# A change to a kernel

A Trainium2 kernel in raw Bass. Each change is traced through the code before it is run; then its result is given, and at the end why.

## The inputs

From the reference program:

~~~python
D_MODEL = 1024
BATCH = 1
SEQ = 1024
DEPTH = 1
DEC_BATCH = 8
DEC_SEQ = 4
PAST_LEN = 8192
PAGE_SIZE = 128
DN_HEADS = 4
DN_DK = 128
DN_DV = 128
DN_CONV = 4
DN_CHUNK = 64
GLA_HEADS = 4
GLA_DK = 64
GLA_DV = 128
GLA_GATE_RANK = 16
GLA_TAU = 16.0
GLA_CHUNK = 64
CONF_DIM = 512
CONF_WIDTH = 31
N_EXPERTS = 64
TOP_K = 8
N_GROUPS = 8
TOPK_GROUPS = 4
EXPERT_FF = 256
SHARED_FF = 256
ROUTE_SCALE = 2.5
MOE_BLOCK = 128
N_BRANCH = 3
BRANCH_DIM = 512
EPS = 1e-6
DN_QK = DN_HEADS * DN_DK
DN_V = DN_HEADS * DN_DV
DN_CONV_CH = 2 * DN_QK + DN_V
GLA_QK = GLA_HEADS * GLA_DK
GLA_V = GLA_HEADS * GLA_DV
IN_SIZES = (DN_CONV_CH, DN_V, DN_HEADS, DN_HEADS, GLA_QK, GLA_QK, GLA_V, GLA_V, GLA_GATE_RANK, 2 * CONF_DIM, N_BRANCH * D_MODEL)
IN_TOTAL = DN_CONV_CH + DN_V + 2 * DN_HEADS + 2 * GLA_QK + 2 * GLA_V + GLA_GATE_RANK + 2 * CONF_DIM + N_BRANCH * D_MODEL
kernel_name = "hybrid_deltanet_gla_conformer_moe_step"
F32 = jnp.float32
~~~

The reference program's inputs, by name, type and shape:

~~~text
x_prompt: float32 [1, 1024, 1024]
x_sample: float32 [8, 4, 1024]
state_delta: float32 [1, 8, 4, 128, 128]
state_delta_conv: float32 [1, 8, 3, 1536]
state_gla: float32 [1, 8, 4, 64, 128]
state_conv: float32 [1, 8, 30, 512]
c_prompt: float32 [1, 1024]
c_sample: float32 [8, 1024]
ada_w: float32 [1, 1024, 6144]
ada_b: float32 [1, 6144]
norm_mix_w: float32 [1, 1024]
w_in: float32 [1, 1024, 7704]
dn_conv_w: float32 [1, 4, 1536]
dn_A_log: float32 [1, 4]
dn_dt_bias: float32 [1, 4]
dn_norm_w: float32 [1, 128]
gla_gate_w: float32 [1, 16, 256]
gla_gate_b: float32 [1, 256]
gla_norm_w: float32 [1, 128]
conf_dw_w: float32 [1, 31, 512]
conf_dw_b: float32 [1, 512]
conf_ln_w: float32 [1, 512]
conf_ln_b: float32 [1, 512]
w_branch: float32 [1, 3, 512, 1024]
w_out: float32 [1, 1024, 1024]
norm_ffn_w: float32 [1, 1024]
router_w: float32 [1, 1024, 64]
router_bias: float32 [1, 64]
exp_w_gate: float32 [1, 64, 1024, 256]
exp_w_up: float32 [1, 64, 1024, 256]
exp_w_down: float32 [1, 64, 256, 1024]
sh_w_gate: float32 [1, 1024, 256]
sh_w_up: float32 [1, 1024, 256]
sh_w_down: float32 [1, 256, 1024]
final_norm_w: float32 [1024]
~~~

## The kernel

This version passes the check below. Parts that the changes do not touch are left out, as marked.

~~~python
from contextlib import ExitStack
import concourse.bass as bass
from concourse import mybir
F32 = mybir.dt.float32
ACT = mybir.ActivationFunctionType
ALU = mybir.AluOpType
AX = mybir.AxisListType
P = 128
D = 1024
KT = D // P
SEQ = 1024
SB, SL = 8, 4
NS = SB * SL
T = SEQ + NS
NCH = 3
CW = T // NCH
C = 128
NC = SEQ // C
H = 4
LEVELS = 7
DNK, DNC = 3, 12
GDK = 64
CFK, CFC = 30, 4
NSEQ = 1 + SB
# ... lines 25 to 27 left out
RB, RG, RT, RE = 0, 32, 64, 96
# ... lines 29 to 52 left out
        self.eng, self.sem, self.n, self.base = eng, sem, 0, 0
# ... lines 54 to 74 left out
def bcast(ap, *shape):
    return ap.to_broadcast([ap.shape[0], *shape])
# ... lines 77 to 86 left out
        self.oT = self.big[:, 0:12 * T].rearrange("p (a b) -> p a b", b=T)
        self.work = self.big[:, 12 * T:12 * T + WORK]
        self.hT = self.big[:, 12 * T + WORK:].rearrange("p (a b) -> p a b", b=T)
        self.ident = sb("ident", P)
# ... lines 91 to 94 left out
        self.inseq = sb("inseq", SB)
        self.carry = sb("carry", T)
        self.pick = sb("pick", 3 * H, P)
# ... lines 98 to 101 left out
        self.ps = ctx.enter_context(nc.psum_tensor("ps", [P, 8, 512], F32))
    def sem(self, name):
        self.sems.append(self.nc.alloc_semaphore(name))
        return self.sems[-1]
# ... lines 106 to 112 left out
def setup(k, first_loads):
    nc, a, ps = k.nc, k.a, k.ps
# ... lines 115 to 130 left out
    ident_done, dstep = k.sem("ident_done"), k.sem("setup_dve_step")
    PARTS = ((0, 4 * P, 7, 0), (4 * P, SEQ, 1, 0), (SEQ, T, 0, P))
    with nc.Block() as block:
# ... lines 134 to 158 left out
        def _(g):
            st = Steps(g, pool_step)
            g.memset(eps[:, :], EPS).then_inc(eps_ready, 1)
            st(g.memset(k.ident[:, :], 0.0))
            g.affine_select(out=k.ident[:, :], in_=k.ident[:, :], compare_op=ALU.not_equal, fill=1.0,
# ... lines 164 to 167 left out
            g.memset(k.inseq[:, :], 1.0)
# ... lines 169 to 172 left out
            g.affine_select(out=k.causal[:, :], in_=k.causal[:, :], compare_op=ALU.is_ge, fill=0.0,
                            base=0, pattern=[[1, C]], channel_multiplier=-1)
# ... lines 175 to 179 left out
            st(g.memset(k.carry[:, 0:SEQ:C], 0.0))
            g.memset(k.carry[:, SEQ:T:SL], 0.0)
            for l in range(LEVELS):
                s = 1 << l
                v = k.pair[:, l, :].rearrange("p (b h r) -> p b h r", h=2, r=s)[:, :, 1, :]
                g.affine_select(out=v, in_=v, compare_op=ALU.is_ge, fill=0.0, base=0,
                                pattern=[[-2 * s, C // (2 * s)], [0, s]], channel_multiplier=1)
            cs = k.causal_s[:, :].rearrange("p (b r) -> p b r", r=SL)
            g.affine_select(out=cs, in_=cs, compare_op=ALU.is_ge, fill=0.0, base=0,
                            pattern=[[SL, SB], [1, SL]], channel_multiplier=-1)
            g.affine_select(out=k.inseq[:, :], in_=k.inseq[:, :], compare_op=ALU.is_ge, fill=0.0, base=0,
                            pattern=[[-SL, SB]], channel_multiplier=1)
            st(g.tensor_copy(k.pair[:, LEVELS, :], k.ident[:, :]))
            for l in range(LEVELS):
                s = 1 << l
                v = k.pair[:, l, :].rearrange("p (b h r) -> p b h r", h=2, r=s)[:, :, 1, :]
                g.affine_select(out=v, in_=v, compare_op=ALU.is_ge, fill=0.0, base=s - 1,
                                pattern=[[2 * s, C // (2 * s)], [0, s]], channel_multiplier=-1)
            g.affine_select(out=cs, in_=cs, compare_op=ALU.is_ge, fill=0.0, base=0,
# ... lines 199 to 207 stand in the diff
        @block.scalar
        def _(act):
            act.wait_ge(c_loaded, 32)
            act.wait_ge(c_zeroed, 1)
            act.activation(csl[0:NSEQ, :], cin[0:NSEQ, :], ACT.Silu).then_inc(silu_done, 1)
            for t in range(NC + 1):
# ... lines 214 to 219 left out
                act.activation(k.xT[:, 4:8, t * P:t * P + n], ps[:, 3 + 2 * (t % 2), :].rearrange("p (k n) -> p k n", k=4)[:, :, 0:n],
                               ACT.Copy).then_inc(x_copied, 1)
            act.wait_ge(squared, NC + 1)
            act.wait_ge(eps_ready, 1)
            act.activation(rstd[:, :], rstd[:, :], ACT.Sqrt, scale=1.0 / D, bias=eps[:, :]).then_inc(rooted, 1)
            act.wait_ge(ada_used, KT)
            act.activation(k.mod_rows[:, :], ps[:, 6, :], ACT.Copy).then_inc(mod_copied, 1)
            act.wait_ge(normed, 2)
            act.wait_ge(mod_ready, 1)
            for j in range(5, KT):
                act.activation(k.hT[:, j, 0:SEQ], k.hT[:, j, 0:SEQ], ACT.Identity, scale=k.mod[:, KT + j, 0:1], bias=k.mod[:, j, 0:1])
        @block.tensor
        def _(pe):
            pe.wait_ge(ident_done, 1)
            pe.wait_ge(silu_done, 1)
            for j in range(KT):
                ins = pe.transpose(ps[:, 1, j * 32:(j + 1) * 32], csl[0:32, j * P:(j + 1) * P], k.ident[0:32, 0:32])
            ins.then_inc(c_turned, 1)
            for t in range(NC + 1):
# ... lines 239 to 243 left out
                for j in range(KT):
                    ins = pe.transpose(ps[:, 2 + 2 * (t % 2) + j // 4, (j % 4) * P:(j % 4) * P + n], xin[0:n, t, j * P:(j + 1) * P],
                                       k.ident[0:n, 0:n])
                ins.then_inc(x_turned, 1)
                if t == 3:
                    pe.wait_ge(prm_loaded, 160)
                    pe.transpose(ps[:, 0, 0:N_PRM], prm_in[0:N_PRM, :], k.ident[0:N_PRM, 0:N_PRM]).then_inc(p_turned, 1)
# ... lines 251 to 305 left out
        ins = pe.matmul(k.ps[32 * j:32 * j + 32, bank, :], k.cT[:, x, :], slot[:, j * 512:(j + 1) * 512],
                        start=(x == 0), stop=(x == KT - 1))
# ... lines 308 to 310 left out
        ins = pe.transpose(k.ps[:, bank, u * P:(u + 1) * P], k.mod_rows[:, u * P:(u + 1) * P], k.ident[:, :])
    return ins
def add_mod(k, v, g, bank, st):
    m = k.mod[:, 16 * g:16 * g + 16, :]
    ins = v.tensor_tensor(m.rearrange("p (j u) s -> p j u s", u=4),
                          k.ps[:, bank, :].rearrange("p (u j s) -> p j u s", u=4, j=4)[:, :, :, 0:NSEQ],
                          bcast(k.prm[:, 16 * g:16 * g + 16].rearrange("p (j u) -> p j u", u=4).unsqueeze(3), 4, 4, NSEQ), ALU.add)
# ... lines 318 to 320 left out
    scale = k.mod[:, (1 if g == 0 else 4) * KT:(2 if g == 0 else 5) * KT, :]
    c0 = PRM["norm_mix_w" if g == 0 else "norm_ffn_w"]
    return v.scalar_tensor_tensor(scale, scale, 1.0, bcast(k.prm[:, c0:c0 + KT].unsqueeze(2), KT, NSEQ), ALU.add, ALU.mult)
def delta_project(k):
    nc, a, ps = k.nc, k.a, k.ps
    w = Area(k.work[:, :])
    k.qkv = w.take(DNC, T)
    k.low = w.take(T)
    NT9 = NC + 1
    k.gcol, k.Gcol, k.eG, k.eLast, k.coef, k.kdec, k.inv_k, k.sum_q = (w.take(NT9, H) for _ in range(8))
# ... lines 331 to 340 left out
    before = spare.take(DNC, SB, DNK)
# ... lines 342 to 359 left out
    silu_done, dstep, astep = k.sem("qkv_silu_done"), k.sem("qkv_dve_step"), k.sem("qkv_act_step")
# ... lines 361 to 379 left out
    with nc.Block() as block:
# ... lines 381 to 401 left out
        def _(pe):
# ... lines 403 to 406 left out
            pe.transpose(ps[:, 7, 0:4 * DNC], taps_in, k.ident[64:64 + 4 * DNC, 64:64 + 4 * DNC]).then_inc(st_turned, 1)
# ... lines 408 to 481 left out
        def _(act):
            st = Steps(act, astep)
            act.sem_inc(silu_done, 2)
            act.activation(cin[:, 0, 0:DNK], k.ones[:, 0:DNK], ACT.Copy, scale=0.0).then_inc(emptied[0], 1)
# ... lines 486 to 490 left out
            act.activation(cin[:, 1, 0:DNK], k.ones[:, 0:DNK], ACT.Copy, scale=0.0).then_inc(emptied[1], 1)
# ... lines 492 to 497 left out
            def evacuate(i):
                for u in range(2):
# ... lines 500 to 503 left out
                    act.activation(cs[:, u, :, DNK:], ps[:, 3 * u + 2, CW - NS:CW].rearrange("p (s l) -> p s l", l=SL),
                                   ACT.Copy).then_inc(emptied[u], 1)
# ... lines 506 to 510 left out
            for i in range(NBK):
                evacuate(i)
                if i in mod_at:
# ... lines 514 to 516 left out
                    act.activation(k.mod_rows[:, :], ps[:, 7, :], ACT.Copy).then_inc(mod_copied, 1)
                silu(i)
            for b in range(NBK, NBQ):
                evacuate(b)
                if b == NBK:
# ... lines 522 to 524 left out
                    act.activation(k.kdec[:, :, :], k.kdec[:, :, :], ACT.Exp).then_inc(G_exp, 1)
                for x in range(4 * (b - NBK), 4 * (b - NBK) + 4):
# ... lines 527 to 530 left out
                    act.activation(sq[:, x % 4, :], k.qkv[:, x, :], ACT.Square).then_inc(squared, 1)
# ... lines 532 to 539 left out
        def _(v):
# ... lines 541 to 590 left out
            v.tensor_tensor(k.kdec[:, :, :], k.eLast[:, :, :], k.Gcol[:, :, :], ALU.subtract).then_inc(G_copied, 1)
# ... lines 592 to 612 left out
            v.tensor_tensor(k.kdec[:, :, :], k.kdec[:, :, :], k.coef[:, :, :], ALU.mult)
            v.wait_ge(tails_turned, 1)
            v.wait_ge(silu_done, 2 * NBQ + 2)
            v.tensor_copy(tails_rows[32:32 + SB * DNK, :].rearrange("p (b n) -> p b n", n=512), ps[0:SB * DNK, 3:6, :])\
             .then_inc(tails_copied, 1)
OUTS = [("y_prompt", (1, SEQ, D)), ("y_sample", (SB, SL, D)),
        ("prompt_state_delta", (1, 1, H, P, P)), ("prompt_state_delta_conv", (1, 1, DNK, DNC * P)),
# ... lines 620 to 625 stand in the diff
def delta_rule(k):
    nc, a, ps = k.nc, k.a, k.ps
    w = Area(k.work[:, k.work_after_qkv:])
    k.gla = k.xT
    lo, hi = Area(k.oT[:, 0:4, :].rearrange("p a b -> p (a b)")), Area(k.oT[:, 8:12, :].rearrange("p a b -> p (a b)"))
# ... lines 631 to 633 left out
    dec, am, XY = lo.take(H, C), lo.take(H, 2, C), lo.take(H, 2, C)
    P1, ke, kd = lo.take(H, C), lo.take(H, C), lo.take(H, C)
    vs, nwT = hi.take(H, C), hi.take(H, C)
    lv = [hi.take(H, C) for _ in range(2)]
    x, qe, eGr, S = hi.take(H, C), hi.take(H, C), hi.take(H, C), hi.take(H, C)
    bias, bias_s = lo.take(C), hi.take(NS)
    win = a["w_in"][0].rearrange("(k p) n -> p k n", p=P)
    LS = 2
    F0 = 6
    (rows_filled, prod_filled, turned_filled, first_filled, left_filled, level_filled, w_filled, x_filled, o_filled, s_filled) = (
        k.sem("dr_" + n + "_filled") for n in ("rows", "prod", "turned", "first", "left", "level", "w", "x", "o", "s"))
    (arg_done, dec_done, eg_done, prod_done, kv_done, level_ready, y0_done, x0_done, qe_done, left_done, level_done, w_done,
# ... lines 646 to 662 stand in the diff
        return (2 * NLV * i if i < NC else 2 * NLV * NC) + 2 * (l - 1) + p + 1
    def inverse_at(i, l, p):
        return 2 * (NLV - 1) * i + 2 * (l - 1) + p + 1
    def head_bank(p, lo_, hi_, n):
        return ps[0:n, 2 * p:2 * p + 2, lo_:hi_]
# ... lines 668 to 689 left out
    with nc.Block() as block:
        @block.sync
        def _(sp):
# ... lines 693 to 700 left out
            sp.wait_ge(qe_done, NC)
            for h in range(H):
                sp.dma_start(k.qkv[:, h, 0:SEQ].rearrange("p (b e) -> p b e", b=SB),
                             a["state_delta"][0, :, h].rearrange("b d e -> d b e")).then_inc(s0_loaded, 16)
            for f in range(GLA_TILES, GLA_TILES + 3):
                sp.wait_ge(fill_filled, NCH * (f - 2))
                load_tile(sp, f)
            sp.wait_ge(s_done, 2 * NC + 1)
# ... lines 709 to 715 stand in the diff
        @block.tensor
        def _(pe):
            fed = [0]
            def fill(to):
                while fed[0] < to:
                    u, j = divmod(fed[0], KT)
                    f, c = divmod(u, NCH)
# ... lines 723 to 732 left out
            for i in range(NC + 1):
                n, levels, cols = tokens(i)
                if i:
                    pe.wait_ge(o_done, 2 * i - 1)
# ... lines 737 to 741 left out
                for h in range(H):
                    pe.wait_ge(s_done, 2 * i + h // 2 if i else 1)
                    kT = k.qkv[:, H + h, cols]
                    pe.matmul(ps[0:n, h, 0:n], kT, k.qkv[:, h, cols], start=True, stop=True)
                    pe.matmul(ps[0:n, h, n:2 * n], kT, kT, start=True, stop=True).then_inc(prod_filled, 1)
                fill(filled_by[i, "products"])
                for p in (1, 0):
                    if p and i:
                        pe.wait_ge(o_done, 2 * i)
                    if p == 0:
                        pe.wait_ge(arg_done, i + 1)
                        pe.wait_ge(eg_done, i + 1)
# ... lines 754 to 757 left out
                    ins.then_inc(turned_filled, 1)
# ... lines 759 to 766 left out
                for l in range(1, levels):
# ... lines 768 to 779 left out
                    for p in range(2):
                        pe.wait_ge(left_done, level_at(i, l, p))
                        for h in (2 * p, 2 * p + 1):
                            ins = pe.matmul(ps[0:n, h, n:2 * n], P1[0:n, h, 0:n], XY[0:n, h, 1, 0:n], start=True, stop=True)
                        ins.then_inc(level_filled, 1)
                    fill(filled_by[i, "levelxy", l])
                    if l < levels - 1:
                        for p in range(2):
                            pe.wait_ge(level_done, level_at(i, l, p))
                            for hh in range(2):
                                h = 2 * p + hh
                                ins = pe.transpose(ps[0:n, 4 + p, hh * n:(hh + 1) * n], XY[0:n, h, 1, 0:n], k.ident[0:n, 0:n])
                            ins.then_inc(inv_filled, 1)
                    fill(filled_by[i, "levelx", l])
                for p in range(2):
                    pe.wait_ge(level_done, level_at(i, levels - 1, p))
                    for hh in range(2):
                        h = 2 * p + hh
                        ins = pe.matmul(ps[:, 4 + p, hh * n:(hh + 1) * n], ke[0:n, h, :], XY[0:n, h, 1, 0:n], start=True, stop=True)
                    ins.then_inc(w_filled, 1)
# ... lines 800 to 802 left out
                for p in range(2):
                    pe.wait_ge(w_done, 2 * i + p + 1)
                    for h in (2 * p, 2 * p + 1):
                        pe.matmul(ps[:, h, 0:C], XY[:, h, 1, :], vs[:, h, :], start=True, stop=False)
                        ins = pe.matmul(ps[:, h, 0:C], nwT[:, h, :], S[:, h, :], start=False, stop=True)
                    ins.then_inc(x_filled, 1)
                fill(filled_by[i, "new"])
                pe.wait_ge(qe_done, i + 1)
                for p in range(2):
                    pe.wait_ge(x_done, 2 * i + p + 1)
                    for hh in range(2):
                        h = 2 * p + hh
                        pe.matmul(ps[:, 4 + p, hh * C:(hh + 1) * C], S[:, h, :], qe[:, h, :], start=True, stop=False)
                        ins = pe.matmul(ps[:, 4 + p, hh * C:(hh + 1) * C], x[:, h, :], am[:, h, 0, :], start=False, stop=True)
                    ins.then_inc(o_filled, 1)
                    for h in (2 * p, 2 * p + 1):
                        ins = pe.matmul(ps[:, h, 0:C], kd[:, h, :], x[:, h, :], start=True, stop=True)
                    ins.then_inc(s_filled, 1)
# ... lines 821 to 859 stand in the diff
            def drain(by):
                while (drained[0] + 1) * KT <= by:
                    u = drained[0]
                    f, c = divmod(u, NCH)
                    cs = slice(c * CW, (c + 1) * CW)
                    act.wait_ge(fill_filled, u + 1)
                    dst = k.gla[:, f, cs] if f < 8 else k.oT[:, 4 + f - 8, cs]
                    act.activation(dst, ps[:, F0 + u % 2, 0:CW], ACT.Copy, scale=GDK ** -0.5 if f < 2 else 1.0).then_inc(fill_drained, 1)
                    drained[0] += 1
            for i in range(NC + 1):
# ... lines 870 to 882 stand in the diff
                act.activation(dec[0:n, :, 0:n], dec[0:n, :, 0:n], ACT.Exp).then_inc(dec_done, 1)
                act.activation(eGr[:, :, 0:n], ps[:, 4, 0:H * n].rearrange("p (h n) -> p h n", h=H), ACT.Exp).then_inc(eg_done, 1)
                drain(filled_by[i, "products"])
                key_value(1)
                drain(filled_by[i, "turned1"])
                key_value(0)
                drain(filled_by[i, "first"])
                for l in range(1, levels):
                    for p in range(2):
                        act.wait_ge(left_filled, level_at(i, l, p))
                        act.activation(P1[0:n, 2 * p:2 * p + 2, 0:n], ps[0:n, 4 + p, 0:2 * n].rearrange("p (h n) -> p h n", h=2),
                                       ACT.Copy).then_inc(left_done, 1)
                    if l < levels - 1:
                        drain(filled_by[i, "levelxy", l])
                        for p in range(2):
                            act.wait_ge(inv_filled, inverse_at(i, l, p))
                            act.activation(XY[0:n, 2 * p:2 * p + 2, 0, 0:n], ps[0:n, 4 + p, 0:2 * n].rearrange("p (h n) -> p h n", h=2),
                                           ACT.Copy).then_inc(inv_done, 1)
# ... lines 901 to 906 stand in the diff
                    break
                drain(filled_by[i, "new"])
                for p in range(2):
                    act.wait_ge(o_filled, 2 * i + p + 1)
# ... lines 911 to 931 stand in the diff
                        g.wait_ge(first_filled, 2 * i + 2)
                        g.wait_ge(y0_done, i + 1)
                    elif l > 2:
                        g.wait_ge(left_filled, level_at(i, l - 2, 1))
                    g.tensor_tensor(lv[l % 2][0:n, :, 0:n], am[0:n, :, 1, 0:n], bcast(k.pair[0:n, l, 0:n].unsqueeze(1), H, n), ALU.mult)\
                     .then_inc(level_ready, 1)
        @block.vector
        def _(v):
            v.tensor_scalar(bias[:, :], k.causal[:, :], -1.0, 1e30, ALU.add, ALU.mult)
            v.tensor_scalar(bias_s[0:NS, :], k.causal_s[0:NS, :], -1.0, 1e30, ALU.add, ALU.mult).then_inc(bias_done, 1)
            v.memset(S[:, :, :], 0.0).then_inc(s_done, 1)
            v.wait_ge(bias_done, 1)
            for i in range(NC + 1):
                n, levels, cols = tokens(i)
                eye = k.ident[0:n, 0:n]
# ... lines 947 to 952 left out
                for h in range(H):
                    v.wait_ge(prod_filled, H * i + h + 1)
                    v.scalar_tensor_tensor(am[0:n, h, :, 0:n], ps[0:n, h, 0:2 * n].rearrange("p (a n) -> p a n", a=2),
                                           k.coef[0:n, i, h:h + 1], bcast(dec[0:n, h, 0:n].unsqueeze(1), 2, n), ALU.mult, ALU.mult)\
                     .then_inc(prod_done, 1)
                v.wait_ge(level_ready, LEVELS * i + 1)
                v.tensor_tensor(XY[0:n, :, 1, 0:n], bcast(eye.unsqueeze(1), H, n), lv[0][0:n, :, 0:n], ALU.subtract).then_inc(y0_done, 1)
                for p in range(2):
# ... lines 961 to 968 stand in the diff
                        hs = slice(2 * p, 2 * p + 2)
                        v.tensor_tensor(XY[0:n, hs, 1, 0:n], XY[0:n, hs, 1, 0:n], head_bank(p, n, 2 * n, n), ALU.subtract)\
                         .then_inc(level_done, 1)
                if i == NC:
                    break
                for p in range(2):
                    v.wait_ge(x_filled, 2 * i + p + 1)
                    v.tensor_copy(x[:, 2 * p:2 * p + 2, :], head_bank(p, 0, C, C)).then_inc(x_done, 1)
                for p in range(2):
                    v.wait_ge(s_filled, 2 * i + p + 1)
# ... lines 979 to 1004 stand in the diff
def gla_rule(k):
    nc, a, ps = k.nc, k.a, k.ps
    bcum = k.oT[:, 8:10, :]
    lg, ab = k.oT[:, 10, :], k.oT[:, 11, :]
    t = Area(k.oT[:, 10:12, :].rearrange("p a b -> p (a b)"))
    w = Area(k.work[:, 0:8 * T])
    pick_w, carry_w = Area(k.pick[:, :, :].rearrange("p a b -> p (a b)")), Area(k.carry[:, :])
# ... lines 1012 to 1015 left out
    E = [[w.take(LEVELS + 2, C) for _ in range(2)], [w.take(LEVELS + 2, C), pick_w.take(LEVELS + 2, C)]]
    Kf = [w.take(LEVELS + 1, C) for _ in range(2)]
    kdv = [(w, pick_w)[p].take(3, P) for p in range(2)]
    AT = [w.take(C) for _ in range(H)]
    fac = w.take(T)
    S = [carry_w.take(2, P) for _ in range(2)]
    head_q, head_f = carry_w.take(H, NS), carry_w.take(H, NS)
    prod = [t.take(LEVELS + 1, C) for _ in range(2)]
    src, z = k.qkv[:, 2 * H:3 * H, :], k.oT[:, 0:H, :]
# ... lines 1025 to 1027 left out
    S0 = [k.gla[0:GDK, h, 0:SEQ].rearrange("p (b e) -> p b e", b=SB) for h in range(H)]
    vexp = [x.rearrange("p a b -> p (a b)")[:, 0:SB * P] for x in (Kf[0], Kf[1], E[1][0], E[1][1])]
    B4, B5, F0 = 4, 5, 6
    L_filled, L_drained, T_filled, T_drained, O_filled, O_drained, S_filled, S_drained = (
        k.sem("gr_" + x) for x in ("levels_filled", "levels_drained", "turned_filled", "turned_drained",
                                   "out_filled", "out_drained", "state_filled", "state_drained"))
    diff_ready, exp_ready, kf_ready, kq_ready, at_ready, vexp_ready, astep, stored, shifted = (
        k.sem("gr_" + x) for x in ("diff_ready", "exp_ready", "kf_ready", "kq_ready", "at_ready", "vexp_ready", "act_step", "state_stored",
# ... lines 1036 to 1038 left out
    lg_abs, lg_ln, bcum_done, squared, rooted, inverted, oa_done, dstep = (
        k.sem("gr_" + x) for x in ("lg_abs", "lg_ln", "bcum_done", "squared", "rooted", "inverted", "oa_done", "dve_step"))
# ... lines 1041 to 1077 left out
    with nc.Block() as block:
        @block.sync
        def _(sp):
# ... lines 1081 to 1084 left out
            for h in range(H):
                sp.dma_start(S0[h], a["state_gla"][0, :, h].rearrange("b d e -> d b e")).then_inc(s0_loaded[h], 16)
# ... lines 1087 to 1090 left out
            for h in range(H):
                sp.wait_ge(S_drained, NC + 1 + 2 * (h + 1))
                sp.dma_start(a["sample_state_gla"][0, :, h].rearrange("b d e -> d b e"), S0[h]).then_inc(stored, 16)
            sp.wait_ge(stored, 16 * 2 * H)
        @block.tensor
        def _(pe):
# ... lines 1097 to 1130 left out
            for i in range(NC + 1):
                n, levels, _, cols = tokens(i)
                u = i % 2
                for p in range(2):
                    pe.wait_ge(kq_ready, 2 * i + p + 1)
                    pe.wait_ge(L_drained, 4 * i + 2 * p + 2)
                    for l in range(levels + 1):
                        for hh in range(2):
# ... lines 1139 to 1142 left out
                            else:
                                pe.matmul(out, k.gla[r, 2 + p, cols], k.gla[r, p, cols], start=True, stop=True).then_inc(L_filled, 1)
# ... lines 1145 to 1181 left out
            for m in range(2 * H):
                h, half = divmod(m, 2)
                p, hh = divmod(h, 2)
                pe.wait_ge(S_drained, NC + m if m else NC + 1)
                pe.wait_ge(vexp_ready, h + 1)
                pe.matmul(ps[0:GDK, B5 if m % 2 else 0, :], kdv[p][:, 0, GDK * hh:GDK * hh + GDK],
                          vexp[h][:, half * 512:(half + 1) * 512], start=True, stop=True).then_inc(S_filled, 1)
        @block.scalar
        def _(act):
            done = [0]
            def drain(to):
                while done[0] < len(units) and ends[done[0]] <= to:
# ... lines 1194 to 1201 left out
                    if kind == "gates":
# ... lines 1203 to 1205 left out
                        if c == NCH - 1:
                            act.wait_ge(lg_abs, y + 1)
                            act.activation(ab[:, :], ab[:, :], ACT.Exp, scale=-1.0).then_inc(astep, 1)
# ... lines 1209 to 1217 left out
            def decays(i, p):
# ... lines 1219 to 1222 left out
                act.activation(E[u][p][:, :, 0:n], E[u][p][:, :, 0:n], ACT.Exp, scale=-1.0).then_inc(exp_ready, 1)
# ... lines 1224 to 1231 left out
            for i in range(NC + 1):
                n, _, _, cols = tokens(i)
                for p in range(2):
# ... lines 1235 to 1238 left out
                    act.activation(kdv[p][0:n, :, :].rearrange("p a b -> p (a b)"), ps[0:n, B4, 0:3 * P], ACT.Copy).then_inc(T_drained, 1)
# ... lines 1240 to 1248 left out
                act.activation(k.gla[:, 4:8, cols], ps[:, B4, :].rearrange("p (h n) -> p h n", h=H), ACT.Copy).then_inc(O_drained, 1)
# ... lines 1250 to 1258 left out
            act.activation(k.gla[:, 4:8, SEQ:T], ps[:, B4, 0:H * NS].rearrange("p (h n) -> p h n", h=H), ACT.Copy).then_inc(O_drained, 1)
            drain(points[NC, "end"])
        @block.gpsimd
        def _(g):
            def differences(i, p):
                n, levels, length, cols = tokens(i)
# ... lines 1265 to 1281 left out
            def queries(i, p):
                n, _, _, cols = tokens(i)
                e = E[i % 2][p][:, 0:LEVELS, 0:n]
                g.wait_ge(kf_ready, 2 * i + p + 1)
                g.tensor_tensor(e, bcast(k.gla[:, p, cols].unsqueeze(1), LEVELS, n), e, ALU.mult).then_inc(kq_ready, 1)
# ... lines 1287 to 1295 left out
        def _(v):
# ... lines 1297 to 1338 left out
            def keys(i, p):
                n, _, _, cols = tokens(i)
# ... lines 1341 to 1345 left out
                v.tensor_tensor(e[:, LEVELS, 0:n], k.gla[:, p, cols], e[:, LEVELS + 1, 0:n], ALU.mult).then_inc(kf_ready, 1)
# ... lines 1347 to 1403 left out
            for h in range(H):
# ... lines 1405 to 1408 left out
                v.tensor_tensor(vexp[h][0:NS, :].rearrange("p (b e) -> p b e", b=SB),
                                bcast(kdv[p][0:NS, 1 + hh, :].unsqueeze(1), SB, P),
                                bcast(k.inseq[0:NS, :].unsqueeze(2), SB, P), ALU.mult).then_inc(vexp_ready, 1)
            drain(points[NC, "end"])
            for m in range(2 * H):
                h, half = divmod(m, 2)
# ... lines 1415 to 1422 left out
def conformer_and_merge(k):
    nc, a, ps = k.nc, k.a, k.ps
# ... lines 1425 to 1429 left out
    cs, before, taps = w.take(SB, CFK + SL), w.take(CFC, SB * CFK), w.take(CFK + 1, CFC)
# ... lines 1431 to 1454 left out
    filled, by_act, by_dve, dstep, stored = (k.sem("cm_" + x) for x in ("side_filled", "side_by_act", "side_by_dve", "dve_step", "stored"))
# ... lines 1456 to 1476 left out
    with nc.Block() as block:
        @block.sync
        def _(sp):
# ... lines 1480 to 1485 left out
            sp.dma_start(a["sample_state_conv"][0, :, 0:CFK - SL, :], a["state_conv"][0, :, SL:CFK, :]).then_inc(stored, 16)
            for q in range(2, NI):
# ... lines 1488 to 1492 left out
                if q == 16:
                    sp.wait_ge(by_act, drains("tail", 1, 0))
                    sp.dma_start(a["prompt_state_conv"][0, 0], last[0:CFK, 0, :]).then_inc(tails_stored, 16)
                    for b in range(SB):
                        sp.dma_start(a["sample_state_conv"][0, b, CFK - SL:CFK, :], last[b * SL:(b + 1) * SL, 1, :]).then_inc(tails_stored, 16)
# ... lines 1498 to 1505 left out
        def _(pe):
# ... lines 1507 to 1551 left out
            for q in range(NI):
                pe.wait_ge(w_loaded[q % 2], 32 * (q // 2 + 1))
                gate(q)
                if q == 0:
# ... lines 1556 to 1559 left out
                    pe.transpose(ps[:, 3, 0:NTAP], taps_in[0:NTAP, :], k.ident[0:NTAP, 0:NTAP]).then_inc(st_turned, 1)
# ... lines 1561 to 1564 left out
        def _(act):
# ... lines 1566 to 1572 left out
            for q in range(NI):
# ... lines 1574 to 1581 left out
                if q == 12:
                    for x, n in enumerate((CFK, NS)):
                        act.wait_ge(filled, order["tail", x, 0] + 1)
                        act.activation(last[0:n, x, :], ps[0:n, bank_of(("tail", x, 0)), :], ACT.Copy).then_inc(by_act, 1)
# ... lines 1586 to 1707 left out
def project_out(k):
    nc, a, ps = k.nc, k.a, k.ps
# ... lines 1710 to 1716 left out
    squared, gathered, summed, rooted, turned, inverted, spread, normed, sampled, modulated, logits, dstep, stopped = (
# ... lines 1718 to 1722 left out
    with nc.Block() as block:
# ... lines 1724 to 1785 left out
        def _(act):
# ... lines 1787 to 1795 left out
            act.activation(root[0:1, 2 * CW:T], ps[0:1, 0, 0:CW], ACT.Sqrt, scale=1.0 / D, bias=eps[0:1, :]).then_inc(rooted, 1)
# ... lines 1797 to 1801 left out
            act.activation(chunks(k.logits_T), ps[0:E_N, 3:6, 0:CW], ACT.Copy).then_inc(stopped, 1)
        @block.vector
        def _(v):
# ... lines 1805 to 1822 left out
            scale = k.mod[:, 4 * KT:5 * KT, 1:NSEQ]
            s = k.hT[:, :, SEQ:T].rearrange("p k (s l) -> p k s l", l=SL)
            for j in range(KT):
                v.tensor_tensor(k.hT[:, j, 0:SEQ], k.xT[:, j, 0:SEQ], wide, ALU.mult).then_inc(normed, 1)
                if j == 0:
                    st(v.tensor_tensor(k.hT[:, :, SEQ:T], k.xT[:, :, SEQ:T], bcast(ps[:, 7, 0:NS].unsqueeze(1), KT, NS), ALU.mult))
                    st(v.tensor_tensor(s, s, bcast(scale.unsqueeze(3), KT, SB, SL), ALU.mult))
                    v.tensor_tensor(s, s, bcast(k.mod[:, 3 * KT:4 * KT, 1:NSEQ].unsqueeze(3), KT, SB, SL), ALU.add).then_inc(sampled, 1)
# ... lines 1831 to 1855 left out
def route(k):
    nc, a, ps = k.nc, k.a, k.ps
# ... lines 1858 to 1862 left out
    grp, before = w.take(NT, NG), w.take(NG, NG)
# ... lines 1864 to 1891 left out
    with nc.Block() as block:
# ... lines 1893 to 2002 left out
        def _(act):
# ... lines 2004 to 2008 left out
            def gate_up(i):
# ... lines 2010 to 2013 left out
                act.activation(chunks(su if i % 2 else sg), ps[:, b:b + 3, 0:CW], ACT.Copy if i % 2 else ACT.Silu).then_inc(q["sh_drained"], 1)
            for t in range(NT):
                n = tokens_of(t)
                for half in range(2):
# ... lines 2018 to 2022 left out
                    act.activation(r, ps[0:n, 3 + x % 3, :].rearrange("p (g c j) -> p g c j", g=2, j=KT), ACT.Copy).then_inc(q["u_drained"], 1)
# ... lines 2024 to 2026 left out
            for m in range(SH_DOWN):
                act.wait_ge(q["sh_filled"], m + 5)
                act.activation(chunks(k.hT[:, m, :]), ps[:, 3 * (m % 2):3 * (m % 2) + 3, 0:CW], ACT.Copy).then_inc(q["sh_drained"], 1)
        @block.vector
        def _(v):
# ... lines 2032 to 2102 left out
            for t in range(NT + 1):
                if t < NT:
# ... lines 2105 to 2108 left out
                    v.tensor_tensor(at_blk[t % 2][:, :, 0, :], bcast(blk[:, t, :].unsqueeze(2), TOPK, NBLK),
                                    bcast(iota_f.unsqueeze(1), TOPK, NBLK), ALU.is_equal).then_inc(q["lanes_ready"], 1)
# ... lines 2111 to 2133 left out
    for c, bank in enumerate(banks):
# ... lines 2135 to 2139 left out
def experts(k):
    nc, a, ps = k.nc, k.a, k.ps
# ... lines 2142 to 2161 left out
    with nc.Block() as block:
# ... lines 2163 to 2284 left out
        def _(act):
# ... lines 2286 to 2288 left out
            def copy_y(n, u):
# ... lines 2290 to 2292 left out
                act.activation(y_out[:, u, 0:512], ps[:, 5, :], ACT.Copy).then_inc(y_by_act, 1)
            def copy_hid(n, u):
                act.wait_ge(hid_turned, n + 1)
                act.activation(hidT[:, u, :, :].rearrange("p a b -> p (a b)"), ps[:, 4, 0:FF], ACT.Copy).then_inc(hid_copied, 1)
# ... lines 2297 to 2369 left out
def finish(k):
    nc, a, ps = k.nc, k.a, k.ps
# ... lines 2372 to 2377 left out
    spread_ready, spread_turned, rows_ready, turned, summed, scaled, rooted, finished, eps_ready, dstep = (
# ... lines 2379 to 2382 left out
    with nc.Block() as block:
# ... lines 2384 to 2397 left out
        def _(g):
            g.memset(eps[:, :], EPS).then_inc(eps_ready, 1)
            g.tensor_copy(spread[0][:, :, :], bcast(k.mod[:, 5 * KT:6 * KT, 0:1], KT, P)).then_inc(spread_ready, 1)
            g.tensor_copy(spread[1].rearrange("p k (s l) -> p k s l", l=SL),
                          bcast(k.mod[:, 5 * KT:6 * KT, 1:NSEQ].unsqueeze(3), KT, SB, SL)).then_inc(spread_ready, 1)
            c0 = PRM["final_norm_w"]
            g.tensor_copy(spread[2][:, :, :], bcast(k.prm[:, c0:c0 + KT].unsqueeze(2), KT, P)).then_inc(spread_ready, 1)
# ... lines 2405 to 2423 left out
        def _(act):
# ... lines 2425 to 2430 left out
            for t in range(NT):
# ... lines 2432 to 2435 left out
                act.activation(total[0:n, t:t + 1], total[0:n, t:t + 1], ACT.Sqrt, scale=1.0 / D, bias=eps[0:n, :]).then_inc(rooted, 1)
# ... lines 2437 to 2496 left out
~~~

## The check

Each version is built for the chip and then run in the instruction-level simulator with its race detector on. The run must end, and the outputs must be finite and agree with the reference within bounds. A version can fail by a data race, a semaphore race, a deadlock, NaN or inf, wrong values, a read of memory that it has not written, or a refusal by the build. The simulator fills memory that was never written with NaN and refuses most reads of bytes that still belong to an earlier tile.

## Change 1, to the kernel above

~~~diff
--- before.py
+++ after.py
@@ -199,9 +199,6 @@
                             pattern=[[-SL, SB], [0, SL]], channel_multiplier=1)
             g.affine_select(out=k.inseq[:, :], in_=k.inseq[:, :], compare_op=ALU.is_ge, fill=0.0, base=SL - 1,
                             pattern=[[SL, SB]], channel_multiplier=-1)
-            for h in range(H):
-                for n, r in enumerate((RG + h, RB + h, RE + h)):
-                    g.tensor_copy(k.pick[:, 3 * h + n, :], bcast(k.ident[:, r:r + 1], P))
             for j in range(8):
                 ins = g.tensor_copy(k.pick8[:, j, :], bcast(k.ident[:, j:j + 1], P))
             ins.then_inc(consts_done, 1)
@@ -620,6 +617,7 @@
         ("prompt_state_gla", (1, 1, H, GDK, P)), ("prompt_state_conv", (1, 1, CFK, CFC * P)),
         ("sample_state_delta", (1, SB, H, P, P)), ("sample_state_delta_conv", (1, SB, DNK, DNC * P)),
         ("sample_state_gla", (1, SB, H, GDK, P)), ("sample_state_conv", (1, SB, CFK, CFC * P))]
+SW = 36 * SB
 FILL = dict(rows=1, products=1, turned1=2, turned0=4, first=2, level=1, levelxy=1, levelx=1, solved=2, new=2, end=2)
 PER_CHUNK = 32
 GLA_TILES = 12
@@ -646,17 +644,23 @@
      x_done, o_done, s_done) = (
         k.sem("dr_" + n) for n in ("arg_done", "dec_done", "eg_done", "prod_done", "kv_done", "level_ready", "y0_done", "x0_done",
                                    "qe_done", "left_done", "level_done", "w_done", "x_done", "o_done", "s_done"))
-    kd_zeroed = k.sem("dr_kd_zeroed")
+    nwx = k.pick[:, :, :].rearrange("p a b -> p (a b)")[:, 0:H * SW].rearrange("p (h w) -> p h w", h=H)
+    kdecq, inq = (k.pick[:, :, :].rearrange("p a b -> p (a b)")[:, H * SW + x:H * SW + y] for x, y in ((0, 1), (1, 1 + SB)))
+    qex = k.oT[:, 0:4, :].rearrange("p a b -> p (a b)")[:, 5 * H * C:5 * H * C + H * SW].rearrange("p (h w) -> p h w", h=H)
+    kdq, osr = nwT[:, 0, :], nwT[:, 1, :]
+    vexp = k.qkv[:, H, 0:SEQ]
+    nwx_zeroed, columns_ready, kq_filled, kdq_done, os_copied, ot_filled, dstep = (
+        k.sem("dr_sample_" + n) for n in ("w_zeroed", "columns_ready", "key_turned", "key_done", "o_copied", "o_turned", "dve_step"))
     bias_done, fill_loaded = k.sem("dr_bias_done"), [k.sem(f"dr_fill_loaded{s}") for s in range(3)]
     k.fill_loaded, k.fill_loads = fill_loaded, [16 * (GLA_TILES // 3)] * 3
     gw_zeroed, k.gw_loaded = k.sem("dr_gw_zeroed"), k.sem("dr_gw_loaded")
     fill_filled, fill_drained = k.sem("dr_fill_filled"), k.sem("dr_fill_drained")
     inv_filled, inv_done = k.sem("dr_inv_filled"), k.sem("dr_inv_done")
     s0_loaded, s_stored = k.sem("dr_s0_loaded"), k.sem("dr_state_stored")
-    xs_filled, xs_done, xt_filled, xt_done, os_filled, os_done, vexp_ready, ss_filled, ss_done = (
-        k.sem("dr_sample_" + n) for n in ("x_filled", "x_done", "turned_filled", "turned_done", "o_filled", "o_done", "vexp_ready",
-                                          "s_filled", "s_done"))
+    xs_filled, xs_done, os_filled, vexp_ready, ss_filled, ss_done = (
+        k.sem("dr_sample_" + n) for n in ("x_filled", "x_done", "o_filled", "vexp_ready", "s_filled", "s_done"))
     NLV = LEVELS - 1
+    SS_BANK = (3, 4, 5, 0)
     def tokens(i):
         return (C, LEVELS, slice(i * C, (i + 1) * C)) if i < NC else (NS, LS, slice(SEQ, T))
     def level_at(i, l, p):
@@ -709,7 +713,7 @@
             for h in range(H):
                 sp.dma_start(a["prompt_state_delta"][0, 0, h], S[:, h, :]).then_inc(s_stored, 16)
             for h in range(H):
-                sp.wait_ge(ss_done, 2 * (h + 1))
+                sp.wait_ge(ss_done, H + h + 1)
                 sp.dma_start(a["sample_state_delta"][0, :, h].rearrange("b d e -> d b e"),
                              k.qkv[:, h, 0:SEQ].rearrange("p (b e) -> p b e", b=SB)).then_inc(s_stored, 16)
             sp.wait_ge(s_stored, 16 * 2 * H)
@@ -821,39 +825,38 @@
                 fill(filled_by[i, "end"])
             pe.wait_ge(s0_loaded, 16 * H)
             S0 = [k.qkv[:, h, 0:SEQ].rearrange("p (b e) -> p b e", b=SB) for h in range(H)]
-            for p in range(2):
-                pe.wait_ge(w_done, 2 * NC + p + 1)
-                for h in (2 * p, 2 * p + 1):
-                    pe.matmul(ps[:, h, 0:NS], vs[0:NS, h, :], XY[0:NS, h, 1, 0:NS], start=True, stop=False)
-                    for b in range(SB):
-                        ins = pe.matmul(ps[:, h, b * SL:(b + 1) * SL], S0[h][:, b, :], nwT[:, h, b * SL:(b + 1) * SL],
-                                        start=False, stop=(b == SB - 1))
-                ins.then_inc(xs_filled, 1)
+            quad = [slice(NS * h, NS * h + NS) for h in range(H)]
+            pe.wait_ge(w_done, 2 * NC + 2)
+            for h in range(H):
+                pe.matmul(ps[quad[h], 0, 0:P], XY[0:NS, h, 1, 0:NS], vs[0:NS, h, :], start=True, stop=False)
+            for b in range(SB):
+                for h in range(H):
+                    ins = pe.matmul(ps[quad[h], 0, 0:P], nwx[:, h, b * NS:(b + 1) * NS], S0[h][:, b, :], start=False, stop=(b == SB - 1))
+            ins.then_inc(xs_filled, 1)
+            for h in range(H):
+                ins = pe.matmul(ps[quad[h], 4, 256:256 + P], k.qkv[:, H + h, SEQ:T], k.ident[:, :], start=True, stop=True)
+            ins.then_inc(kq_filled, 1)
             fill(filled_by[NC, "new"])
-            for p in range(2):
-                pe.wait_ge(xs_done, p + 1)
-                for hh in range(2):
-                    ins = pe.transpose(ps[0:NS, 4 + p, hh * P:(hh + 1) * P], nwT[:, 2 * p + hh, 0:NS], k.ident[:, :])
-                ins.then_inc(xt_filled, 1)
+            pe.wait_ge(xs_done, 1)
             fill(filled_by[NC, "end"])
             pe.wait_ge(qe_done, NC + 1)
-            for p in range(2):
-                pe.wait_ge(xt_done, p + 1)
-                for h in (2 * p, 2 * p + 1):
-                    pe.matmul(ps[:, h, 0:NS], x[0:NS, h, :], am[0:NS, h, 0, 0:NS], start=True, stop=False)
-                    for b in range(SB):
-                        ins = pe.matmul(ps[:, h, b * SL:(b + 1) * SL], S0[h][:, b, :], qe[:, h, b * SL:(b + 1) * SL],
-                                        start=False, stop=(b == SB - 1))
-                ins.then_inc(os_filled, 1)
-            for m in range(2 * H):
-                h, half = divmod(m, 2)
-                pe.wait_ge(vexp_ready, h + 1)
-                if m == 0:
-                    pe.wait_ge(os_done, 2)
-                if m >= 4:
-                    pe.wait_ge(ss_done, m - 3)
-                pe.matmul(ps[:, 4 * (m % 2) + m // 2 % 2, :], kd[:, h, :], k.qkv[:, H + h, half * 512:(half + 1) * 512],
-                          start=True, stop=True).then_inc(ss_filled, 1)
+            for h in range(H):
+                pe.matmul(ps[quad[h], 1, 0:P], am[0:NS, h, 0, 0:NS], x[0:NS, h, :], start=True, stop=False)
+            for b in range(SB):
+                for h in range(H):
+                    ins = pe.matmul(ps[quad[h], 1, 0:P], qex[:, h, b * NS:(b + 1) * NS], S0[h][:, b, :], start=False, stop=(b == SB - 1))
+            ins.then_inc(os_filled, 1)
+            pe.wait_ge(vexp_ready, 1)
+            pe.wait_ge(kdq_done, 1)
+            for half in range(2):
+                for h in range(H):
+                    if half:
+                        pe.wait_ge(ss_done, h + 1)
+                    pe.matmul(ps[:, SS_BANK[h], :], kdq[quad[h], :], vexp[quad[h], half * 512:(half + 1) * 512],
+                              start=True, stop=True).then_inc(ss_filled, 1)
+                if half == 0:
+                    pe.wait_ge(os_copied, 1)
+                    pe.transpose(ps[:, 2, 0:P], osr, k.ident[:, :]).then_inc(ot_filled, 1)
         @block.scalar
         def _(act):
             drained = [0]
@@ -870,13 +873,12 @@
                 n, levels, cols = tokens(i)
                 def key_value(p):
                     act.wait_ge(turned_filled, 2 * i + (1 if p else 2))
-                    if i == NC:
-                        act.wait_ge(kd_zeroed, 1)
                     for hh in range(2):
                         h = 2 * p + hh
                         kk, vv = ps[0:n, 4 + p, 2 * hh * P:(2 * hh + 1) * P], ps[0:n, 4 + p, (2 * hh + 1) * P:(2 * hh + 2) * P]
                         act.activation(ke[0:n, h, :], kk, ACT.Copy, scale=k.eG[0:n, i, h:h + 1])
-                        act.activation(kd[0:n, h, :], kk, ACT.Copy, scale=k.kdec[0:n, i, h:h + 1])
+                        if i < NC:
+                            act.activation(kd[0:n, h, :], kk, ACT.Copy, scale=k.kdec[0:n, i, h:h + 1])
                         ins = act.activation(vs[0:n, h, :], vv, ACT.Copy, scale=k.inv_k[0:n, i, h:h + 1])
                     ins.then_inc(kv_done, 1)
                 act.wait_ge(arg_done, i + 1)
@@ -901,6 +903,12 @@
                 drain(filled_by[i, "levelx", levels - 1])
                 for p in range(2):
                     act.wait_ge(w_filled, 2 * i + p + 1)
+                    if i == NC:
+                        act.wait_ge(nwx_zeroed, 1)
+                        act.activation(nwx[:, 2 * p:2 * p + 2, :].rearrange("p h (b r) -> p h b r", b=SB)[:, :, :, 0:SL],
+                                       ps[:, 4 + p, 0:2 * NS].rearrange("p (h b l) -> p h b l", h=2, l=SL), ACT.Copy, scale=-1.0)\
+                           .then_inc(w_done, 1)
+                        continue
                     act.activation(nwT[:, 2 * p:2 * p + 2, 0:n], ps[:, 4 + p, 0:2 * n].rearrange("p (h n) -> p h n", h=2),
                                    ACT.Copy, scale=-1.0).then_inc(w_done, 1)
                 if i == NC:
@@ -911,21 +919,27 @@
                     act.activation(k.qkv[:, 2 * H + 2 * p:2 * H + 2 * p + 2, cols],
                                    ps[:, 4 + p, 0:2 * C].rearrange("p (h n) -> p h n", h=2), ACT.Copy).then_inc(o_done, 1)
                 drain(filled_by[i, "end"])
+                if i == 0:
+                    for h in range(H):
+                        q = slice(h * NS, (h + 1) * NS)
+                        act.activation(kdecq[q], k.kdec[0:NS, NC, h:h + 1], ACT.Copy).then_inc(columns_ready, 1)
+                        act.activation(inq[q], k.inseq[0:NS, :], ACT.Copy).then_inc(columns_ready, 1)
+            act.wait_ge(kq_filled, 1)
+            act.wait_ge(columns_ready, 2 * H)
+            act.activation(kdq, ps[:, 4, 256:256 + P], ACT.Copy, scale=kdecq).then_inc(kdq_done, 1)
+            act.wait_ge(xs_filled, 1)
+            for h in range(H):
+                ins = act.activation(x[0:NS, h, :], ps[h * NS:(h + 1) * NS, 0, 0:P], ACT.Copy)
+            ins.then_inc(xs_done, 1)
             drain(filled_by[NC, "new"])
-            for p in range(2):
-                act.wait_ge(xt_filled, p + 1)
-                act.activation(x[0:NS, 2 * p:2 * p + 2, :], ps[0:NS, 4 + p, 0:2 * P].rearrange("p (h n) -> p h n", h=2), ACT.Copy)\
-                   .then_inc(xt_done, 1)
             drain(filled_by[NC, "end"])
         @block.gpsimd
         def _(g):
             g.memset(k.gla_gw[:, :, :], 0.0).then_inc(gw_zeroed, 1)
+            g.memset(nwx[:, :, :], 0.0).then_inc(nwx_zeroed, 1)
             g.wait_ge(bias_done, 1)
             for i in range(NC + 1):
                 n, levels, _ = tokens(i)
-                if i == NC:
-                    g.wait_ge(s_filled, 2 * NC)
-                    g.memset(kd[:, :, :], 0.0).then_inc(kd_zeroed, 1)
                 g.wait_ge(prod_done, H * (i + 1))
                 for l in range(levels):
                     if l == 2:
@@ -961,8 +975,9 @@
                     v.wait_ge(first_filled, 2 * i + p + 1)
                     v.tensor_tensor(XY[0:n, 2 * p:2 * p + 2, 0, 0:n], bcast(eye.unsqueeze(1), 2, n), head_bank(p, 0, n, n), ALU.subtract)\
                      .then_inc(x0_done, 1)
-                v.wait_ge(eg_done, i + 1)
-                v.tensor_tensor(qe[:, :, 0:n], k.qkv[:, 0:H, cols], eGr[:, :, 0:n], ALU.mult).then_inc(qe_done, 1)
+                if i < NC:
+                    v.wait_ge(eg_done, i + 1)
+                    v.tensor_tensor(qe[:, :, 0:n], k.qkv[:, 0:H, cols], eGr[:, :, 0:n], ALU.mult).then_inc(qe_done, 1)
                 for l in range(1, levels):
                     for p in range(2):
                         v.wait_ge(level_filled, level_at(i, l, p))
@@ -979,26 +994,31 @@
                     for h in (2 * p, 2 * p + 1):
                         ins = v.scalar_tensor_tensor(S[:, h, :], S[:, h, :], k.eLast[:, i, h:h + 1], ps[:, h, 0:C], ALU.mult, ALU.add)
                     ins.then_inc(s_done, 1)
-            for p in range(2):
-                v.wait_ge(xs_filled, p + 1)
-                v.tensor_copy(nwT[:, 2 * p:2 * p + 2, 0:NS], head_bank(p, 0, NS, P)).then_inc(xs_done, 1)
-            for h in range(H):
-                v.wait_ge(xt_done, h // 2 + 1)
-                v.tensor_tensor(k.qkv[0:NS, H + h, 0:SEQ].rearrange("p (b e) -> p b e", b=SB),
-                                bcast(x[0:NS, h, :].unsqueeze(1), SB, P), bcast(k.inseq[0:NS, :].unsqueeze(2), SB, P),
-                                ALU.mult).then_inc(vexp_ready, 1)
-            for p in range(2):
-                v.wait_ge(os_filled, p + 1)
-                v.tensor_copy(k.qkv[:, 2 * H + 2 * p:2 * H + 2 * p + 2, SEQ:T], head_bank(p, 0, NS, P)).then_inc(os_done, 1)
+            v.wait_ge(w_filled, 2 * NC + 2)
+            v.memset(qex[:, :, :], 0.0).then_inc(dstep, 1)
+            v.wait_ge(dstep, 1)
+            v.wait_ge(eg_done, NC + 1)
+            v.tensor_tensor(qex[:, :, :].rearrange("p h (b r) -> p h b r", b=SB)[:, :, :, 0:SL],
+                            k.qkv[:, 0:H, SEQ:T].rearrange("p h (b l) -> p h b l", l=SL),
+                            eGr[:, :, 0:NS].rearrange("p h (b l) -> p h b l", l=SL), ALU.mult).then_inc(qe_done, 1)
+            v.wait_ge(xs_filled, 1)
+            v.wait_ge(columns_ready, 2 * H)
+            v.tensor_tensor(vexp.rearrange("p (b e) -> p b e", b=SB), bcast(ps[:, 0, 0:P].unsqueeze(1), SB, P),
+                            bcast(inq.unsqueeze(2), SB, P), ALU.mult).then_inc(vexp_ready, 1)
+            v.wait_ge(os_filled, 1)
+            v.tensor_copy(osr, ps[:, 1, 0:P]).then_inc(os_copied, 1)
             for m in range(2 * H):
-                h, half = divmod(m, 2)
+                half, h = divmod(m, H)
                 v.wait_ge(ss_filled, m + 1)
                 for b in range(4):
                     bb = 4 * half + b
                     S0 = k.qkv[:, h, bb * P:(bb + 1) * P]
                     ins = v.scalar_tensor_tensor(S0, S0, eGr[:, h, bb * SL + SL - 1:bb * SL + SL],
-                                                 ps[:, 4 * (m % 2) + m // 2 % 2, b * P:(b + 1) * P], ALU.mult, ALU.add)
+                                                 ps[:, SS_BANK[h], b * P:(b + 1) * P], ALU.mult, ALU.add)
                 ins.then_inc(ss_done, 1)
+                if m == H - 1:
+                    v.wait_ge(ot_filled, 1)
+                    v.tensor_copy(k.qkv[:, 2 * H:3 * H, SEQ:T], ps[:, 2, 0:P].rearrange("p (h n) -> p h n", h=H))
 GLA_FILL = (6, 6, 1, 6, 6, 1, 2)
 def glu_tiles(k):
     return k.work[:, 8 * T:8 * T + CFC * (CFK + T)].rearrange("p (j t) -> p j t", j=CFC)
~~~

### Trace

1. The diff in order.
 - Setup drops the 12 copies into `k.pick`; `consts_done` stays on the `pick8` copy.
 - `SW = 288` is added.
 - `nwx`, `kdecq` and `inq` are placed in `k.pick`, `qex` in `k.oT[:, 0:4]`, `kdq` and `osr` in `nwT`, `vexp` in `k.qkv[:, H, 0:SEQ]`. Seven semaphores come in; `kd_zeroed`, `xt_*` and `os_done` go.
 - The state store waits on `ss_done` at `H + h + 1`.
 - The PE sample tail stacks heads by quadrant: x in bank 0, keys in bank 4, o in bank 1, its transpose in bank 2, state in banks 3, 4, 5, 0.
 - ACT skips sample `kd`, writes `nwx`, builds columns at i = 0, then `kdq` and `x`.
 - GpSimd zeroes `nwx` and no longer zeroes `kd`.
 - DVE builds `qex`, `vexp` and `osr`, and updates states half by half.

2. Does `nwx` plus its columns fit? `k.pick` has 12·128 = 1536 columns. `nwx` takes 4·288 = 1152, `kdecq` column 1152, `inq` 1153 to 1160. They fit. GpSimd clears only 0 to 1151, so it cannot erase the columns ACT writes at i = 0. ACT's `nwx` write waits on `nwx_zeroed`.

3. Does anything still read the old `k.pick`? The printed later use is `pick_w` in `gla_rule`, an area of 1152 + 384 = 1536, written afresh. The operands of the row matmuls near the top of the PE loop (737 to 741) are left out. A remaining read there would break values; the printed lines show none. This stays open.

4. What lies under `qex`? The `lo` area is `dec` 0–511, `am` 512–1535, `XY` 1536–2559, `P1` 2560–3071, `ke` 3072–3583, `kd` 3584–4095, `bias` 4096–4223, which fills 4·1056 = 4224. `qex` covers 2560–3711: `P1`, `ke` and the first head of `kd`. The clear follows `v.wait_ge(w_filled, 2 * NC + 2)`. The PE has by then read `P1` and `ke`, matmuls completing in order, and ACT wrote both earlier. The last `kd` read was chunk 7's, behind the `s_filled` wait DVE has passed; sample `kd` is not written. `am` and `XY` are untouched. `dstep` separates the clear from the product, and `eg_done` at 9 covers `eGr`.

5. Do the 36-wide blocks select correctly? Block b holds data at 36b to 36b+3; the slice begins at 32b, so data falls at 4b to 4b+3. For b = 0 this is 0–3, for b = 3 it is 12–15, for b = 7 it is 28–31. The next block starts at relative 4b+36, outside; the previous ends at 4b−33, at most −5. The last slice ends at 256, inside 288.

6. x values: `XY` stationary and `vs` moving give [token, value], as in the prompt chunks; `nwx` by `S0` adds each sequence's rows. Each quadrant of bank 0 gets one `start=True`, then eight additions. The Trainium skill's PSUM page puts the zero region at bank × written quadrant, so interleaved heads keep their sums. `w_done` at 18 follows both `level_done` waits, so DVE reads of banks 0 to 3 are finished.

7. Keys: `k.qkv[:, H+h, SEQ:T]` by the identity gives [32, 128] in quadrant h of bank 4. ACT's bank 4 reads ended before `w_done`. `kdq` overwrites `nwT` head 0, last read by the PE in chunk 7, before `kq_filled`. Its scale column is ACT's own earlier write, fenced by `columns_ready` at 8. Columns move from partitions 0–31 to 32h, an aligned start; `kdec` and `inseq` come from earlier blocks.

8. Do ACT and DVE collide on bank 0? ACT does `act.wait_ge(xs_filled, 1)` and reads `ps[h * NS:(h + 1) * NS, 0, 0:P]`; DVE does `v.wait_ge(xs_filled, 1)` and reads `ps[:, 0, 0:P]`. Nothing orders them. The Trainium skill's PSUM page says two engines reading one bank × quadrant together collide on silicon. Both are reads, so no value depends on their order, and whether the simulated check reports read against read is not shown by the code. It is a real chip hazard and the main risk of option B.

9. `vexp` covers all 128 partitions: row 32h+r holds x times `inseq[r, b]`. It overwrites prompt keys of head 0, whose PE reads are over; sample keys sit in SEQ:T. State DMAs load only heads 0 to 3 of `k.qkv`, so they do not meet it.

10. Output: `qe_done` gets 8 increments in the loop and one for `qex`, matching `NC + 1`. `am` by `x` gives [token, value] in bank 1. DVE copies it to `osr` after `os_filled`; the PE transposes after `os_copied`; `ps[:, 2, 0:P]` splits into 4 × 32 tokens as the destination expects. All 128 rows of `osr` are written.

11. State: for half 0, heads 0 to 3 fill banks 3, 4, 5, 0. Bank 4 is free by `kdq_done`, bank 5 by `w_done`, bank 0 by `vexp_ready` (DVE) and `xs_done` (ACT). Operands at partitions 0, 32, 64 and 96 are the row positions the Trainium skill's TensorE page allows, each head using its own bank. For half 1, head h waits `ss_done` h+1. DVE's m = 4·half + h agrees: m = 0 is head 0, m = 3 head 3, m = 7 head 3 second half. The store of head h waits for 5+h, its second half. All `S0` reads by the PE precede these updates.

12. Is there a cycle? The PE issues x and keys, then fills; ACT needs only `kq_filled`, its own `columns_ready` and `xs_filled` before `xs_done`, then drains the fills. DVE's `qex` needs nothing later. `ot_filled` is waited for after m = 3; the PE reaches that transpose after half 0 and `os_copied`, both already possible. No cycle appears.

13. Removed waits: `kd_zeroed` has no reader left. `ke` and `vs` rewrites at the sample follow `turned_filled`, later on the PE than chunk 7's reads. GpSimd still waits on `prod_done` at 36.

14. Weighing: the arithmetic, lifetimes and counts close. Two risks remain: the unordered bank 0 reads of step 8 and an unseen reader of `k.pick`. The riskiest new write is `qex` over `P1` and `ke`, closed by `v.wait_ge(w_filled, 2 * NC + 2)`. No printed line shows a read ordered wrongly against a write, so a pass is forecast, with a bank conflict the first alternative.

Verdict before the run: it passes the check (chance of passing: 66 in 100).

### Result

The version failed with a data race.

~~~text
PsumBankConflict: PSUM bank conflict (core 0): Activation READ(ps) and the earlier DVE READ(ps) both use PSUM bank 0, partitions 0-31, and nothing orders them: the earlier instruction is DVE instruction #442 and engine Activation is only synchronized with DVE instructions through #439.
Prior Instruction I-4655 : DVE TensorTensor wait:S[dr_sample_columns_ready]>=8 out=[dt.float32@big_set+16896:[[39040, 128], [1, 1024]]] in=[dt.float32@ps_set:[[4096, 128], [0, 8], [1, 128]], dt.float32@pick_set+1153:[[1536, 128], [1, 8], [0, 128]]] op=AluOpType.mult  update:S[dr_sample_vexp_ready]++1
Current Instruction I-4040 : ACT Activation wait:S[dr_sample_x_filled]>=1 out=[dt.float32@big_set+10496:[[39040, 32], [1, 128]]] in=[dt.float32@ps_set:[[4096, 32], [1, 128]], 0, 1, 0] func=ActivationFunctionType.Copy 
~~~

## Trying a fix

Step 8 found this. The message's current instruction is ACT's copy to `x`, waiting on `x_filled` at 1; the prior is DVE's `vexp` product, I-4655. Both read bank 0, partitions 0-31. One must wait for the other; ACT's existing `xs_done` supplies that.

~~~diff
--- before.py
+++ after.py
@@ -1002,5 +1002,5 @@
                             k.qkv[:, 0:H, SEQ:T].rearrange("p h (b l) -> p h b l", l=SL),
                             eGr[:, :, 0:NS].rearrange("p h (b l) -> p h b l", l=SL), ALU.mult).then_inc(qe_done, 1)
-            v.wait_ge(xs_filled, 1)
+            v.wait_ge(xs_done, 1)
             v.wait_ge(columns_ready, 2 * H)
             v.tensor_tensor(vexp.rearrange("p (b e) -> p b e", b=SB), bcast(ps[:, 0, 0:P].unsqueeze(1), SB, P),
~~~

`xs_done` is raised by ACT's fourth copy, so all its bank 0 reads precede DVE's, and `xs_filled` stays covered through ACT. ACT needs only `kq_filled`, `columns_ready` and `xs_filled` first, none of which needs `vexp`, so no cycle forms. The count of 1 serves both waiters. The later bank 0 write already waits on `vexp_ready`. The other shared banks appear ordered; the remaining risk is a second fault in the sample tail that this stop hid. Chance of passing: 85 in 100.

The patched version passed the check.

The run confirms that making DVE wait for `xs_done` removes the reported conflict and leaves no other fault that this check finds; the patched version was not run on a chip. The patch cures the fault and keeps the whole change. It gives up the overlap of ACT's four bank 0 copies with DVE's `vexp` product. Making ACT wait on `vexp_ready` before its copies, in place of the patch, would also order the reads; with both waits the two engines would wait for each other.

## Why change 1 failed

The deciding rule is in the Trainium skill's PSUM page: two engines on one bank × quadrant must be ordered, reads against reads included. Before the change, DVE alone read the sample x in banks 0 to 3, and ACT read its transpose in banks 4 and 5, behind the PE's own wait on `xs_done`.

A chip would be at risk: the page measured that pairing of reads raising `PSUM_COLLISION` when the streams overlap.

The trace in hindsight. Step 8 found the exact pair and quoted both waits, then set it aside. Its clause "Both are reads, so no value depends on their order" is false for the chip: the PSUM page it cites says that colliding readers mostly get wrong data. Whether the check reports two reads was a fair doubt, since the printed check does not name bank conflicts, but the pair should have counted as a fault.

Step 14 still listed the bank 0 reads as a risk, yet rested its forecast of a pass on finding no "read ordered wrongly against a write", a narrower rule than the page's.

The arithmetic of steps 2, 4, 5 and 11 recounts correctly. Step 3's open worry about a leftover reader of `k.pick` did not show as a fault: the patched version keeps the same removal and passes in the simulator.

To carry over. When a change lets ACT and DVE both read a PSUM bank and quadrant after the same matmul's semaphore, require a wait between the two reads. A shared producer wait does not order them, and the bank rule covers read against read.
